# A change to a kernel

A Trainium2 kernel in raw Bass. Each change is traced through the code before it is run; then its result is given, and at the end why.

## The inputs

From the reference program:

~~~python
D_MODEL = 1024
BATCH = 1
SEQ = 512
DEPTH = 2
BLOCK_Q = 128
EPS = 1e-6
NEG_INF = -1e30
ROPE_THETA = 10000.0
MLA_HEADS = 8
MLA_Q_RANK = 256
MLA_KV_RANK = 128
MLA_NOPE = 64
MLA_ROPE = 32
MLA_QK = MLA_NOPE + MLA_ROPE
MLA_V = 64
SB_HEADS = 8
SB_DIM = 64
SB_WIDTH = SB_HEADS * SB_DIM
FOX_HEADS = 16
FOX_DIM = 64
FOX_WIDTH = FOX_HEADS * FOX_DIM
D_FF = ((8 * D_MODEL // 3 + 255) // 256) * 256
EVEN_IN = MLA_Q_RANK + MLA_KV_RANK + MLA_ROPE + 3 * SB_WIDTH
EVEN_OUT = MLA_HEADS * MLA_V + SB_WIDTH
ODD_IN = 3 * FOX_WIDTH + FOX_HEADS
ODD_OUT = FOX_WIDTH
DEPTH_2 = 1
N_MEM = 256
MLSTM_HEADS = 4
MLSTM_HEAD_DIM = D_MODEL // MLSTM_HEADS
MLSTM_DIM = MLSTM_HEADS * MLSTM_HEAD_DIM
MLSTM_CHUNK = 128
CONV_WIDTH = 4
SGU_GROUPS = 8
SGU_GROUP_DIM = D_MODEL // SGU_GROUPS
SGU_DIM = SGU_GROUPS * SGU_GROUP_DIM
SGU_CHUNK = 128
N_BRANCH = 2
IN_WIDTHS = (2 * MLSTM_DIM, MLSTM_DIM, MLSTM_DIM, MLSTM_HEADS, MLSTM_HEADS, SGU_DIM, SGU_DIM, N_BRANCH * D_MODEL)
def setup_inputs(seed=0):
    out = dict(first_inputs(seed))
    for name, value in second_inputs(seed + 1).items():
        if name != "x":
            out[name + "_2"] = value
    return out
def setup_inputs(seed=0):
    import zlib
    import numpy as np
    out = dict(_drawn_inputs(seed))
    spreads = {}
    factors = {'l0_mla_q_a_norm': 3.482,
     'l0_mla_q_norm': 2.677,
     'l0_mla_k_norm': 2.927,
     'norm_mix_g_2': 4.083,
     'b_gate_2': 8.0,
     'conv_b_2': 35.214,
     'mh_norm_g_2': 8.0,
     'sgu_norm_g_2': 5.923,
     'b_s_2': 5.2,
     'norm_x_g_2': 8.0,
     'norm_mem_g_2': 8.0,
     'norm_moe_g_2': 3.078,
     'b_rg_2': 29.988,
     'b_re_2': 19.912,
     'norm_f_g_2': 7.947}
    for name, (base, spread) in spreads.items():
        noise = np.random.default_rng([zlib.crc32(name.encode()), seed]).standard_normal(out[name].shape)
        drawn = base * np.exp(spread * noise) if base else spread * noise
        out[name] = __import__('jax').numpy.asarray(drawn.astype(out[name].dtype))
    for name, factor in factors.items():
        out[name] = (out[name] * factor).astype(out[name].dtype)
    return out
~~~

## The kernel

This version passes the check below. Parts that the changes do not touch are left out, as marked.

~~~python
from contextlib import ExitStack
import numpy as np
import concourse.bass as bass
from concourse import mybir
F32 = mybir.dt.float32
I32 = mybir.dt.int32
F32R = mybir.dt.float32r
U32 = mybir.dt.uint32
ALU = mybir.AluOpType
ACT = mybir.ActivationFunctionType
AX = mybir.AxisListType.X
P = 128
S = 512
NT = S // P
D = 1024
KD = D // P
# ... lines 17 to 42 left out
NE = 32
NGR = 4
EPG = NE // NGR
EF = 512
BL = 64
# ... lines 48 to 53 stand in the diff
class Pair:
    def __init__(self, high, low):
        self.h, self.l, self.high_f = high, low, high.bitcast(F32)
# ... lines 57 to 60 left out
        self.eng, self.sem, self.n = eng, sem, 0
    def mark(self, ins):
        self.n += 1
        ins.then_inc(self.sem, 1)
# ... lines 65 to 69 left out
def two_pi():
    c1 = 201.0 / 32.0
    c2 = float(np.round((2.0 * np.pi - c1) * 2.0**20) / 2.0**20)
    return c1, c2, float(np.float32(2.0 * np.pi - c1 - c2))
def kernel_body(nc, I, out):
# ... lines 75 to 79 left out
    def sem(name):
        return ctx.enter_context(nc.semaphore(name))
    with ctx:
# ... lines 83 to 95 left out
        eidx = sb("eidx", [P, NE])
# ... lines 97 to 112 left out
        ft = sb("ft", [1, 1 + NOVER + NE], I32)
# ... lines 114 to 146 left out
        ps = ctx.enter_context(nc.psum_tensor("ps", [P, NBANK, BANK], F32))
# ... lines 148 to 188 left out
        m_si, m_hb, m_tr, m_hh = sem("m_si"), sem("m_hb"), sem("m_tr"), sem("m_hh")
        m_o, m_ul = sem("m_o"), sem("m_ul")
        g_in = [sem(f"g_in{j}") for j in range(8)]
        g_use = sem("g_use")
        if on(7):
            obuf = nc.dram_tensor("expert_rows", [NROWS, D], F32, kind="Internal").ap()
# ... lines 195 to 245 left out
        def high(eng, p):
# ... lines 247 to 252 left out
            else:
                eng.activation(w.h, raw, ACT.Copy).then_inc(w_hi, 1)
        def low(dve, p):
            raw, _, w, _ = pieces[p]
            dve.wait_ge(w_hi, p + 1)
            dve.tensor_tensor(w.l, raw, w.high_f, ALU.subtract).then_inc(w_lo, 1)
        class Quarters:
# ... lines 260 to 269 left out
            def low(self, dve, p, q):
                raw, _, w, _ = pieces[p]
                dve.wait_ge(w_hi, p + 1)
                dve.tensor_tensor(w.l[:, q, :], raw[:, q, :], w.high_f[:, q, :],
                                  ALU.subtract).then_inc(*((w_lq, 1) if q < 3 else (w_lo, 1)))
# ... lines 275 to 307 left out
        class Groups:
            def __init__(self, n, who):
# ... lines 310 to 314 left out
                for g, k in enumerate(self.who):
                    base[k] += 1
                    self.freed.append((sems[k], base[k]))
# ... lines 318 to 332 left out
        class Norm:
# ... lines 334 to 341 left out
            def chunk_act(self, act, k):
# ... lines 343 to 346 left out
                act.activation(self.turned.h[:, k, :], xT[:, k, :], ACT.Copy, scale=self.g(k)).then_inc(n_hi, 1)
            def chunk_dve(self, dve, k):
# ... lines 349 to 354 left out
                dve.scalar_tensor_tensor(out=self.turned.l[:, k, :], in0=xT[:, k, :], scalar=self.g(k),
                                         in1=self.turned.high_f[:, k, :], op0=ALU.mult, op1=ALU.subtract).then_inc(n_lo, 1)
# ... lines 357 to 377 left out
            def row_pe(self, pe, gr, g):
                pe.wait_ge(n_dg, self.row0 + 1)
                pe.matmul(ps[:, gr.bank(g), :], ones[:, :], sq_row, start=True, stop=True).then_inc(n_bc, 1)
            def row_act(self, act, gr, g):
                act.wait_ge(n_bc, self.row0 + 1)
                act.activation(rxb, ps[:, gr.bank(g), :], ACT.Copy).then_inc(n_rxb, 1)
            def wait_col(self, eng):
                eng.wait_ge(n_rx, self.st0 + 1)
            def wait_row(self, eng):
                eng.wait_ge(n_rxb, self.row0 + 1)
# ... lines 388 to 408 left out
        class Thin(Cols):
# ... lines 410 to 417 left out
            def take_act(self, act, dst):
                self.ready(act, 0)
                act.activation(dst, self.src(0), ACT.Copy).then_inc(t_ev, 1)
# ... lines 421 to 430 left out
        def take_act(act, src, dst, scale=1.0):
            act.activation(dst, src, ACT.Copy, scale=scale).then_inc(ea, 1)
# ... lines 433 to 474 left out
        def out_stage(src, wts, gain, row=True, before=None, ready=None, low_at=A0 + 4096, low_rows=False):
# ... lines 476 to 485 left out
            def place(g):
# ... lines 487 to 502 left out
            def act(act, ch):
                for g in range(8):
# ... lines 505 to 509 left out
                    act.activation(oT[place(g)].h, ps[:, g, :].rearrange("p (k s) -> p k s", k=4),
                                   ACT.Copy).then_inc(ea, 1)
# ... lines 512 to 518 left out
            def dve(dve, ch):
                for g in range(8):
# ... lines 521 to 524 left out
                    dve.tensor_tensor(d.l, ps[:, g, :].rearrange("p (k s) -> p k s", k=4), d.high_f,
                                      ALU.subtract).then_inc(ev, 1)
# ... lines 527 to 571 left out
        def ffn(norm, before, wg, wu, wd, gain, row=True):
# ... lines 573 to 611 left out
            def act(act, ch):
                split.start(act)
                for j, (job, kind, f0) in enumerate(jobs):
# ... lines 615 to 617 left out
                    if kind == "up":
                        for q in range(2):
# ... lines 620 to 623 left out
                            act.activation(sil[:, f % 4, :], scaled[:, f % 2, 0, :], ACT.Silu).then_inc(mida, 1)
                        for q in range(2):
                            f = f0 + q
                            act.wait_ge(midv, sc0 + f + 1)
                            act.activation(gu[:, f - (last_f if f >= last_f else 0), :].h, sil[:, f % 4, :],
                                           ACT.Copy).then_inc(ea, 1)
# ... lines 630 to 634 left out
            def dve(dve, ch):
# ... lines 636 to 651 left out
                def rest(f):
                    dve.wait_ge(ea, hi0 + f + 1)
                    d = gu[:, f - (last_f if f >= last_f else 0), :]
                    dve.tensor_tensor(d.l, sil[:, f % 4, :], d.high_f, ALU.subtract).then_inc(ev, 2)
# ... lines 656 to 683 left out
        class Attention:
# ... lines 685 to 756 left out
            def act_preps(self, act, v):
                for n, (at, done, _, d, gain) in enumerate(self.preps):
                    if at == v:
# ... lines 760 to 762 left out
                        act.activation(d, ps[0:d.shape[0], self.prep_bank, :], ACT.Copy, scale=gain).then_inc(s_pre, 1)
            def act_copy(self, act, u):
                if 0 <= u < self.units:
# ... lines 766 to 769 left out
                    act.activation(self.PT[:, u % 2, 0:L], self.turned(u, 0, L), ACT.Copy).then_inc(s_pe, 1)
# ... lines 771 to 852 left out
        class Columns(Attention):
# ... lines 854 to 895 left out
            def act(self, act):
                for v in range(self.units + 6):
# ... lines 898 to 911 left out
                    if v >= 9 and i == 0:
                        act.wait_ge(s_o, self.o0 + NT * h + NT)
                        for src, d in self.gathered(h):
                            act.activation(d.h, src, ACT.Copy).then_inc(s_oh, 1)
            def dve(self, dve, ch):
                for v in range(self.units + 7):
# ... lines 918 to 933 left out
                    if v >= 10 and i == 0:
                        for n, (src, d) in enumerate(self.gathered(h)):
                            dve.wait_ge(s_oh, self.oh0 + self.tiles * h + n + 1)
                            dve.tensor_tensor(d.l, src, d.high_f, ALU.subtract).then_inc(s_ol, 1)
# ... lines 938 to 1070 left out
        if on(1):
# ... lines 1072 to 1146 left out
            def l0_act(act, ch):
# ... lines 1148 to 1150 left out
                for k in range(KD):
                    if k % 2:
                        act.wait_ge(tr, trx + k + 1)
                        act.activation(xT[:, k, :], ps[:, gx.bank(k), :], ACT.Copy).then_inc(ea, 1)
# ... lines 1155 to 1214 left out
            def l0_dve(dve, ch):
# ... lines 1216 to 1260 left out
                for j in range(3):
                    dve.wait_ge(h_hi, j + 1)
                    d = cqT[:, j, :]
                    dve.scalar_tensor_tensor(out=d.l, in0=ps[:, gr0.bank(RT + j), :],
                                             scalar=cols2[:, QA + j:QA + j + 1], in1=d.high_f, op0=ALU.mult,
                                             op1=ALU.subtract).then_inc(ev, 1)
# ... lines 1267 to 1384 left out
            def sb_copy(act, u):
                if 0 <= u < U0:
# ... lines 1387 to 1390 left out
                    act.activation(PT2[:, u % 2, 0:L], ps[:, 5, 0:L], ACT.Copy).then_inc(b_pe, 1)
# ... lines 1392 to 1399 left out
            def sb_less(dve, ch, u, scanned):
                if 0 <= u < U0:
                    p = Pb2[:, u % 4, 0:causal(u)]
                    ch.wait(scanned)
                    dve.tensor_tensor(p, sb_bank(u), p, ALU.subtract).then_inc(b_w, 1)
# ... lines 1405 to 1415 left out
            def drop_sums(po, u):
                if 0 <= u < U0:
                    dg = T1[:, u % 4, causal(u) - P:causal(u)]
                    po.wait_ge(b_sp, u + 1)
                    po.affine_select(out=dg, in_=dg, compare_op=ALU.is_gt, fill=0.0,
                                     base=0, pattern=[[-1, P]], channel_multiplier=1).then_inc(b_m1, 1)
            def drop_weights(po, u):
                if 0 <= u < U0:
                    dg = Pb2[:, u % 4, causal(u) - P:causal(u)]
                    po.wait_ge(b_w, u + 1)
                    po.affine_select(out=dg, in_=dg, compare_op=ALU.is_gt, fill=NEG,
# ... lines 1427 to 1476 left out
        def load_now(name, dst, src):
            s = sem(name)
            late.append((len(stages), dst, src, s))
            return s, 16
        zeroed = sem("zeroed")
        nothing = maskz[:, 0:256].rearrange("p (o c) -> p o c", o=1).to_broadcast([P, 4, 256])
# ... lines 1483 to 1489 stand in the diff
            FW = 65
            PAIR = 4 * NT * FW
# ... lines 1492 to 1529 left out
            def fp_act(act, ch):
                n = 0
                fsp.start(act)
                for job, R, j in qk_jobs:
# ... lines 1534 to 1536 left out
                    for t in range(NT):
# ... lines 1538 to 1541 left out
                        act.activation(head_rows(R, t, j), job.src(t).rearrange("p (a b c) -> p a b c", b=2, c=64),
                                       ACT.Copy, scale=rx[:, t:t + 1]).then_inc(ea, 1)
# ... lines 1544 to 1636 left out
        if on(5):
# ... lines 1638 to 1676 left out
            def mp_act(act, ch):
# ... lines 1678 to 1697 left out
                for c, job in enumerate(vj):
                    msp.before(act, 5 + c)
                    if c:
                        act.wait_ge(i_ct, 1)
                        act.activation(CTm[0:LH, :], ps[0:LH, rows_mix.bank(23), :], ACT.Copy).then_inc(i_ct, 1)
# ... lines 1703 to 1867 left out
            def mg_act(act, ch):
# ... lines 1869 to 1872 left out
                for j, (job, (_, kind, half, _)) in enumerate(zip(gj, spec)):
# ... lines 1874 to 1891 left out
                    if j == GB + 1:
                        for k in range(KD):
                            act.wait_ge(q_mt, k // 2 + 1)
                            act.activation(memT.h[:, k, :], bank2(MEM + k // 2)[:, NM * (k % 2):NM * (k % 2) + NM],
                                           ACT.Copy, scale=gains[:, 8 * G_MEM + k:8 * G_MEM + k + 1]).then_inc(q_mh, 1)
# ... lines 1897 to 2025 left out
        if on(6):
# ... lines 2027 to 2036 left out
            for c in range(2):
                jobs.append((Cols(gr, (0, 6)[c], low_x, S, [(kpc(wq[:, c * 512:c * 512 + 512]), 0)]),
                             cols_to(xq, c), 1.0, "col"))
            for c in range(2):
                jobs.append((Rows(gr, 10 + 2 * c, memT, MT, [(kpc(wkv[:, D + c * 512:D + c * 512 + 512]), 0)], 512),
# ... lines 2042 to 2059 left out
        if on(7):
            NR = 7
            EX = 28672
# ... lines 2063 to 2070 left out
            HS, US, HB = (at(EX, 8192 + 512 * i, 512) for i in range(3))
            pick = [at(EX, 9728 + P * i, P) for i in range(3)] + [at(RT0, 1792, P)]
            identR = at(EX, 9728, P, dt=F32R)
            OH0 = at(EX, 10112, NT, 4 * BL)
            OH = at(EX, 10112, NT, 4 * BL, dt=F32R)
            OB = [at(EX, 11136 + 512 * i, 512) for i in range(2)]
            HT = at(RT0, 0, 4, P)
            XB = at(RT0, 512, KD, BL)
            KEPT = [maskz[:, :], at(RT0, 512, 512)]
            eq = at(RT0, 1024, NT, P)
            OH1 = at(RT0, 1536, NT, BL, dt=F32R)
# ... lines 2082 to 2085 left out
            XT = [chunks_of(actT, i) for i in range(2)]
# ... lines 2087 to 2093 left out
            hits = early_work(944, NOVER, NE)
            T4 = early_work(1456, NT, NGR)
            GO = early_work(1472, NT, NGR)
            extra, before_e, shift, row0, limit, place, key, swap, moved, rank_of, tie, to_last, is_last = (
                early_work(1488 + NE * i, NE) for i in range(13))
            top, far = early_work(1904, 1), early_work(1912, 1)
            val = early_work(1920, 1 + NOVER + NE)
            first_rank = early_work(1968, NT, 4)
            rowi, in_last, t8 = st[:, 0:8], st[:, 8:16], st[:, 16:24]
# ... lines 2103 to 2106 left out
            split.w.append(rw)
            gt = Groups(8, "X")
            for g in range(8):
                gt.freed[g] = norm.freed if g == 1 else (None, 0)
            m_lt, m_lg, m_as, m_rk, m_e1, m_e2 = (sem(n) for n in ("m_lt", "m_lg", "m_as", "m_rk", "m_e1", "m_e2"))
            m_xt, m_id, m_sel, m_xn, m_done = (sem(n) for n in ("m_xt", "m_id", "m_sel", "m_xn", "m_done"))
# ... lines 2113 to 2119 stand in the diff
                return v.rearrange("p (a o) -> p a o", o=1).to_broadcast([P, v.shape[1], n])
            def first_of(dve, ch, oh, vals, m, n, tmpv):
                ch(dve.tensor_reduce(m, vals, AX, ALU.max))
                ch(dve.tensor_tensor(oh, vals, b3(m, n), ALU.is_equal))
# ... lines 2124 to 2126 left out
                ch(dve.tensor_tensor(oh, oh, b3(tmpv, n), ALU.is_equal))
            order = [(0, 0), (0, 1)]
            for n in range(LAST - 1):
                order += [(n + 1, 0), (n + 1, 1), (n, 2)]
            order += [(LAST - 1, 2), (LAST, 0), (LAST, 1), (LAST, 2)]
            for n in range(NB, NB + NOVER):
                order += [(n, j) for j in range(3)]
# ... lines 2134 to 2144 stand in the diff
            def loaded(pe, n, j):
                i = place_of[n, j]
                pe.wait_ge(w_raw[i % NR], 16 * (i // NR + 1))
# ... lines 2148 to 2182 left out
            def pair_of(p):
                return slice(2 * BL * p, 2 * BL * p + 2 * BL)
            def pair_pe(pe, p):
# ... lines 2186 to 2188 left out
                for half in range(2):
                    if p:
                        pe.wait_ge(m_fe, half + 1)
# ... lines 2192 to 2196 left out
            def pair_act(act, p):
                for half in range(2):
                    act.wait_ge(m_fs, 2 * p + half + 1)
                    act.activation(XT[0][:, 4 * half:4 * half + 4, pair_of(p)],
                                   ps[:, 2 + half, :].rearrange("p (k c) -> p k c", k=4), ACT.Copy).then_inc(m_fe, 1)
            def select(pe, s):
                g, b = divmod(s, 4)
                bank = 2 + s % 2
                if s < PAIR_STEPS + 2:
                    pe.wait_ge(m_fe, 4)
                else:
                    pe.wait_ge(m_xe, s - PAIR_STEPS - 1)
                if s >= ONE:
                    pe.wait_ge(m_o1, s - ONE + 1)
                    chunks_now, hot, width = range(KD), OH1, BL
                else:
                    pe.wait_ge(m_oh, g)
                    if s == PAIR_STEPS:
                        pe.wait_ge(m_nl, NT)
                    chunks_now, hot, width = range(2 * b, 2 * b + 2), OH, 4 * BL
# ... lines 2217 to 2222 left out
            def selected(act, s):
                g, b = divmod(s, 4)
# ... lines 2225 to 2231 stand in the diff
                else:
                    act.wait_ge(m_gu, NB + s - ONE - 1)
                    to = XV
                act.activation(to, ps[:, 2 + s % 2, :].rearrange("p (k c) -> p k c", k=to.shape[1]),
                               ACT.Copy).then_inc(m_xe, 1)
            def hot_rows(dve, ch, out, first_row, width, s0):
                ch(dve.tensor_scalar(near, rowi, 1.0 - first_row, None, ALU.add))
                wide = [P, NT, width]
                ch(dve.tensor_tensor(eq[:, :, 0:width],
                                     rank1[:, 0:width].rearrange("p (o s) -> p o s", o=1).to_broadcast(wide),
                                     near[:, 0:NT].rearrange("p (t o) -> p t o", o=1).to_broadcast(wide), ALU.is_equal))
                for t in range(NT):
                    m = dve.scalar_tensor_tensor(out=out[:, t, s0:s0 + width], in0=rank1[:, 0:width],
                                                 scalar=near[:, NT + t:NT + t + 1], in1=eq[:, t, 0:width],
                                                 op0=ALU.is_equal, op1=ALU.add)
# ... lines 2247 to 2249 left out
            def choose(dve, ch, g):
                if g == 1:
                    dve.wait_ge(m_fs, 4)
                else:
                    dve.wait_ge(m_sx, 4 * g - PAIR_STEPS)
                    dve.wait_ge(*((m_o1, 1) if g == 2 else (m_oh, g - 1)))
                ch(hot_rows(dve, ch, OH, 4 * g * BL, 2 * BL, 0))
                hot_rows(dve, ch, OH, (4 * g + 2) * BL, 2 * BL, 2 * BL).then_inc(m_oh, 1)
            def choose_one(dve, ch, s):
                if s == ONE:
                    dve.wait_ge(m_oh, 1)
                else:
                    dve.wait_ge(m_sx, s - PAIR_STEPS)
                    dve.wait_ge(*((m_oh, GROUPS - 1) if s == ONE + 1 else (m_o1, s - ONE)))
                hot_rows(dve, ch, OH1, (NE + s - ONE) * BL, BL, 0).then_inc(m_o1, 1)
            def router_act(act, ch):
                act.activation(identR[:, :], ident[:, :], ACT.Copy).then_inc(m_id, 1)
                act.wait_ge(mm, rw.m0 + 1)
                norm.wait_col(act)
                for t in range(NT):
                    act.wait_ge(m_xt, t + 1)
                    b = 2 + 2 * (t % 3)
                    act.activation(xn[:, t], ps[:, b:b + 2, :].rearrange("p b c -> p (b c)").rearrange(
                        "p (s k) -> p k s", k=KD), ACT.Copy, scale=rx[:, t:t + 1]).then_inc(m_xn, 1)
# ... lines 2274 to 2276 left out
            def router_dve(dve, ch):
                norm.sums_dve(dve, gt, 1)
# ... lines 2279 to 2287 stand in the diff
                dve.wait_ge(m_lg, 1)
                norm.wait_col(dve)
# ... lines 2290 to 2299 left out
                ch.mark(dve.tensor_tensor(T4, G, b3(gm_, NGR), ALU.subtract))
                ch(dve.tensor_scalar(GO, GO, 1.0, 1e30, ALU.subtract, ALU.mult))
# ... lines 2302 to 2311 left out
                dve.tensor_tensor(s1[:, 5, :], m2, m1, ALU.subtract).then_inc(m_e1, 1)
# ... lines 2313 to 2315 left out
                wide = [P, 4 * NT, BL]
                dve.tensor_tensor(OH0.rearrange("p t (b s) -> p (t b) s", s=BL),
                                  rank1[:, 0:BL].rearrange("p (o s) -> p o s", o=1).to_broadcast(wide),
                                  first_rank.rearrange("p t b -> p (t b)").rearrange("p (a o) -> p a o", o=1
                                                                                    ).to_broadcast(wide),
                                  ALU.is_equal).then_inc(m_sel, 1)
                cnt = ps[:, 0, P:P + NE]
                magic = 1.5 * 2.0 ** 23
                ch(dve.tensor_scalar(extra, cnt, 1.0 / BL, -1.0 / BL - 0.5 + 0.5 / BL, ALU.mult, ALU.add))
                ch(dve.tensor_scalar(extra, extra, magic, magic, ALU.add, ALU.max))
                ch.mark(dve.scalar_tensor_tensor(out=key, in0=extra, scalar=magic, in1=tie,
                                                 op0=ALU.subtract, op1=ALU.add))
                ch(dve.tensor_scalar(extra, extra, magic, None, ALU.subtract))
                ch(dve.scalar_tensor_tensor(out=key, in0=key, scalar=1.0, in1=rank_of, op0=ALU.min, op1=ALU.mult))
                ch(dve.tensor_reduce(top, key, AX, ALU.max))
                ch(dve.tensor_scalar(swap, key, top, None, ALU.is_equal))
                ch.mark(dve.tensor_tensor_reduce(moved, swap, to_last, 1.0, 0.0, ALU.mult, ALU.add, far))
                ch(dve.scalar_tensor_tensor(out=key, in0=extra, scalar=1.0, in1=swap, op0=ALU.min, op1=ALU.mult))
                ch.mark(dve.tensor_tensor(place, eidx[:, :], moved, ALU.add))
                ch(dve.tensor_tensor(extra, extra, key, ALU.subtract))
# ... lines 2336 to 2346 stand in the diff
                ch(dve.tensor_scalar(shift, shift, float(BL), float(NE * BL), ALU.mult, ALU.add))
                ch(dve.tensor_tensor(T1, T1, shift.rearrange("p (o e) -> p o e", o=1).to_broadcast([P, NT, NE]),
# ... lines 2349 to 2354 left out
                ch(dve.tensor_reduce(rowi, T32, AX, ALU.add))
# ... lines 2356 to 2362 left out
                wide = [1, NOVER, NE]
                ch.mark(dve.tensor_scalar(val[0:1, 0:1], before_e[0:1, NE - 1:NE], 1.0, None, ALU.add))
                ch.mark(dve.tensor_copy(val[0:1, 1 + NOVER:1 + NOVER + NE], place[0:1, :]))
                ch(dve.tensor_tensor(h1, before_e[0:1, :].rearrange("p (o c) -> p o c", o=1).to_broadcast(wide),
                                     rank1[0:1, 0:NOVER].rearrange("p (q o) -> p q o", o=1).to_broadcast(wide),
                                     ALU.is_lt))
                ch(dve.tensor_reduce(val[0:1, 1:1 + NOVER], h1, AX, ALU.add))
                ch(dve.tensor_scalar(val[0:1, 1:1 + NOVER], val[0:1, 1:1 + NOVER], NE - 1.0, None, ALU.min))
                dve.tensor_copy(ft[0:1, :], val[0:1, :]).then_inc(m_done, 1)
# ... lines 2372 to 2389 stand in the diff
                    loaded(pe, n, j)
# ... lines 2391 to 2432 stand in the diff
                    pe.wait_ge(m_hh, n)
                else:
                    pe.wait_ge(m_hz, 1)
                for j in range(4):
                    m = pe.transpose(ps[:, 1, j * P:j * P + P], HB.rearrange("p (s k) -> p k s", k=4)[:, j, :],
                                     ident[:, :])
                m.then_inc(m_tr, 1)
            def turned_copy(act, n):
# ... lines 2441 to 2484 stand in the diff
                for j in range(4):
                    m = pe.transpose(ps[:, 0, j * P:j * P + P], xT[:, 4 * c + j, t * P:t * P + P], ident[:, :])
                m.then_inc(y_tr, 1)
            def turned_back(act, i):
                t, c = divmod(i, 2)
                act.wait_ge(y_tr, i + 1)
                act.activation(xT[:, 4 * c:4 * c + 4, t * P:t * P + P],
                               ps[:, 0, :].rearrange("p (k s) -> p k s", k=4), ACT.Copy).then_inc(y_ev, 1)
            def last_rows(dve, ch):
# ... lines 2494 to 2503 stand in the diff
                ch(halves(gate_last))
                ch(dve.tensor_scalar(t8, rowi, -1.0, NROWS - 1.0, ALU.mult, ALU.add))
                ch(dve.tensor_tensor(t8, t8, in_last, ALU.mult))
                ch(dve.tensor_tensor(t8, t8, rowi, ALU.add))
                ch(dve.tensor_copy(rowg[:, :], t8))
                for t in range(NT):
                    m = dve.tensor_scalar(pick[t], ident[:, :], row_last[:, t:t + 1], None, ALU.mult)
                m.then_inc(m_lr, 1)
            def rows_to_all(pe):
                pe.wait_ge(m_lr, 1)
                pe.wait_ge(y_ev, 2 * NT)
                for t in range(NT):
                    m = pe.matmul(ps[:, 0, t * P:t * P + P], ones[:, :], pick[t], start=True, stop=True)
                m.then_inc(m_bc, 1)
            def picks(dve):
                dve.wait_ge(m_bc, 1)
                for t in range(NT):
                    m = dve.tensor_scalar(pick[t], ps[:, 0, t * P:t * P + P], slot_at, None, ALU.is_equal)
                m.then_inc(m_sl, 1)
            def over(eng, body):
                n_over = eng.value_load(ft[0:1, 0:1], min_val=0, max_val=NOVER + 1)
                with ExitStack() as nest:
                    for q in range(NOVER):
                        nest.enter_context(eng.If(n_over > q + 1))
                        body(q, NB + q)
# ... lines 2529 to 2531 left out
            def ex_pe(pe, ch):
                router_pe(pe)
                pair_pe(pe, 0)
                gate_up(pe, 0)
                for n in range(NB):
                    if n + 1 < LAST:
                        gate_up(pe, n + 1)
# ... lines 2539 to 2541 left out
                    for s in steps_at.get(n, ()):
                        select(pe, s)
                    if 0 <= n - BACK < 2 * NT:
                        turn_back(pe, n - BACK)
                    if n == BACK + 2 * NT:
# ... lines 2547 to 2560 stand in the diff
                pair_act(act, 0)
                for t in range(NT):
                    act.activation(XH[:, t], xn[:, t], ACT.Copy).then_inc(m_nh, 1)
                gated_act(act, 0)
                act.wait_ge(m_done, 1)
                for n in range(NB):
# ... lines 2567 to 2569 left out
                    for s in steps_at.get(n, ()):
                        selected(act, s)
                    if n + 1 < LAST:
                        gated_act(act, n + 1)
                    (store if n < LAST else keep)(act, n)
# ... lines 2575 to 2581 stand in the diff
                    turned_copy(act, n)
                    store(act, n)
                over(act, body)
            def ex_dve(dve, ch):
                router_dve(dve, ch)
                dve.memset(HB[BL:P, :], 0.0).then_inc(m_hz, 1)
                gated(dve, 0)
                for n in range(NB):
                    if n == 0:
                        dve.wait_ge(m_fs, 4)
                        for t in range(NT):
                            dve.wait_ge(m_nh, t + 1)
# ... lines 2594 to 2603 stand in the diff
                    if n == BACK + 2 * NT - 1:
                        last_rows(dve, ch)
                    if n == BACK + 2 * NT + 1:
                        picks(dve)
                dve.wait_ge(m_done, 1)
                def body(q, n):
                    choose_one(dve, ch, ONE + 1 + q)
# ... lines 2611 to 2625 left out
                v = ss[:, t:t + 1]
                ch(po.tensor_scalar(v, v, 1.0 / D, EPS, ALU.mult, ALU.add))
                po.tensor_tensor(v, v, nhalf[:, :], ALU.pow).then_inc(rsd, 1)
# ... lines 2629 to 2636 stand in the diff
                        po.indirect_dma_start(
                            out=gbuf[2 * t + k], out_offset=None, in_=obuf,
                            in_offset=bass.IndirectOffsetOnAxis(ap=rowg[:, k * NT + t:k * NT + t + 1], axis=0),
# ... lines 2640 to 2673 left out
                        act.wait_ge(ssd, ss5 + t)
                    act.activation(in_turn(fsq), tile_of(t), ACT.Square, accum_out=ss[:, t:t + 1]).then_inc(ssd, 1)
# ... lines 2676 to 2686 stand in the diff
        def run(eng, which, chain):
            ch = Chain(eng, chain)
# ... lines 2689 to 2700 left out
        @block.tensor
        def _(pe):
            run(pe, 0, phase)
        @block.scalar
        def _(act):
            run(act, 1, ach)
        @block.vector
        def _(dve):
            run(dve, 2, vch)
        @block.gpsimd
        def _(po):
            run(po, 3, pch)
        @block.sync
        def _(sp):
# ... lines 2715 to 2720 left out
            for c, (loads, kt, n, _) in enumerate(chunks):
# ... lines 2722 to 2733 left out
                if FIRST_ZERO <= c < FIRST_ZERO + len(blocks_to_zero):
                    if c == FIRST_ZERO:
                        sp.wait_ge(c_id, 1)
                    table, n = blocks_to_zero[c - FIRST_ZERO]
                    sp.dma_start(table[n * P:n * P + P, :].rearrange("p (a c) -> p a c", c=256),
                                 nothing).then_inc(zeroed, 16)
            assert len(chunks) >= FIRST_ZERO + len(blocks_to_zero)
            if on(7):
                def load(i, e):
                    n, j = order[i]
                    src = I[("w1_2", "w3_2", "w2_2")[j]][0, bass.ds(e, 1)].rearrange("o (p k) c -> p (o k) c", p=P)
                    if i >= NR:
                        last_n, kind = order[i - NR]
                        sp.wait_ge(m_dn if kind == 2 else m_gu, last_n + 1)
                    sp.dma_start(raw_matrix(n, j), src).then_inc(w_raw[i % NR], 16)
# ... lines 2749 to 2751 left out
                for i in range(3 * NB):
# ... lines 2753 to 2757 left out
                    if n not in at_turn:
                        if n_over is None:
                            sp.wait_ge(m_done, 1)
                            n_over = sp.value_load(ft[0:1, 0:1], min_val=0, max_val=NOVER + 1)
                        at_turn[n] = expert_of(sp, NOVER + n)
                    load(i, at_turn[n])
                with ExitStack() as nest:
                    for q in range(NOVER):
                        nest.enter_context(sp.If(n_over > q + 1))
                        e = expert_of(sp, q)
                        for j in range(3):
                            load(3 * (NB + q) + j, e)
# ... lines 2770 to 2797 left out
~~~

## The check

Each version is built for the chip and then run in the instruction-level simulator with its race detector on. The run must end, and the outputs must be finite and agree with the reference within bounds. A version can fail by a data race, a semaphore race, a deadlock, NaN or inf, wrong values, a read of memory that it has not written, or a refusal by the build. The simulator fills memory that was never written with NaN and refuses most reads of bytes that still belong to an earlier tile.

## Change 1, to the kernel above

~~~diff
--- before.py
+++ after.py
@@ -48,6 +48,7 @@
 NB = NE
 LAST = NE - 1
 FIXED = 4
+TWICE = 16
 NOVER = 15
 NROWS = 3200
 START, END = 1, 7
@@ -1483,7 +1484,7 @@
         FIRST_ZERO = 10
         blocks_to_zero = []
         if on(7):
-            blocks_to_zero = [(obuf, n) for n in range(LAST * BL // P, NROWS // P)]
+            blocks_to_zero = [(obuf, n) for n in range(NE * BL // P, NROWS // P)]
         if on(2):
             norm, split = ffn(norm, split, I["l0_w_gate"], I["l0_w_up"], I["l0_w_down"], G_A1, False)
         if on(3):
@@ -2113,7 +2114,7 @@
             y_tr, y_ev, m_lr, m_bc, m_sl = (sem(n) for n in ("y_tr", "y_ev", "m_lr", "m_bc", "m_sl"))
             m_fs, m_fe, m_nh, m_nl = (sem(n) for n in ("m_fs", "m_fe", "m_nh", "m_nl"))
             m_oh, m_sx, m_xe, m_o1 = (sem(n) for n in ("m_oh", "m_sx", "m_xe", "m_o1"))
-            m_gu, m_lgt, m_hz, m_dn = (sem(n) for n in ("m_gu", "m_lgt", "m_hz", "m_dn"))
+            m_gu, m_hz, m_dn = (sem(n) for n in ("m_gu", "m_hz", "m_dn"))
             m_st = [sem("m_st0"), sem("m_st1")]
             w_raw = w_moe + [sem(f"w_raw{i}") for i in range(NS, NR)]
             def b3(v, n):
@@ -2134,11 +2135,25 @@
             place_of = {m: i for i, m in enumerate(order)}
             PAIR_STEPS, GROUPS = 4, NE // 4
             ONE = PAIR_STEPS * GROUPS
-            steps_at = {1: [4, 5], 2: [6, 7], LAST - 3: [ONE]}
-            for n in range(3, ONE - 5):
-                steps_at[n] = [n + 5]
+            steps_at = {n: [] for n in range(NB)}
+            for s in range(PAIR_STEPS, ONE):
+                g = s // 4
+                n = s - 5 if g <= TWICE // 4 else s - 6
+                steps_at[max(n, {1: 1 + s % 4 // 2, TWICE // 4 + 1: TWICE - 1}.get(g, n))].append(s)
+            steps_at[LAST - 5].append(ONE)
             def block_of(n):
-                return n if n < NB else n + 1
+                return n if n <= TWICE else n + 1
+            def turn_of(block):
+                return block if block <= TWICE else block - 1
+            o_after, st_after, st_done = [], [], [0, 0]
+            for n in range(NB + NOVER):
+                o_after.append((o_after[-1] if n else 0) + (2 if n in (TWICE, LAST) else 1))
+                for p in range(2):
+                    if n == TWICE:
+                        st_done[p] += 16
+                    elif n != LAST and n % 2 == p:
+                        st_done[p] += 32
+                st_after.append(tuple(st_done))
             def raw_matrix(n, j):
                 i = place_of[n, j]
                 return raws[i % NR].rearrange("p (k c) -> p k c", c=(EF, EF, D)[j])
@@ -2225,7 +2240,7 @@
                 act.wait_ge(m_sx, s - PAIR_STEPS + 1)
                 if s < ONE:
                     if g > 1 and b == 0:
-                        act.wait_ge(m_gu, 4 * g - 4)
+                        act.wait_ge(m_gu, turn_of(4 * g - 5) + 1)
                     to = XT[g % 2][:, 2 * b:2 * b + 2, :]
                 elif s == ONE:
                     to = XB
@@ -2279,9 +2294,9 @@
                 dve.wait_ge(mm, rw.m0 + 1)
                 dve.tensor_copy(LT[0:NGR + NE, :], ps[0:NGR + NE, 0, :]).then_inc(m_lt, 1)
                 ch.mark(dve.memset(As[:, NT, :], 0.0))
-                ch.mark(dve.tensor_scalar(tie, eidx[:, :], float(LAST), 1.0 / BL, ALU.is_equal, ALU.mult))
-                ch.mark(dve.tensor_scalar(is_last, eidx[:, :], float(LAST), -1.0, ALU.is_equal, ALU.mult))
-                ch.mark(dve.tensor_scalar(to_last, eidx[:, :], -1.0, float(LAST), ALU.mult, ALU.add))
+                ch.mark(dve.tensor_scalar(tie, eidx[:, :], float(TWICE), 1.0 / BL, ALU.is_equal, ALU.mult))
+                ch.mark(dve.tensor_scalar(is_last, eidx[:, :], float(TWICE), -1.0, ALU.is_equal, ALU.mult))
+                ch.mark(dve.tensor_scalar(to_last, eidx[:, :], -1.0, float(TWICE), ALU.mult, ALU.add))
                 ch(dve.tensor_scalar(rank_of, eidx[:, :], 1.0, None, ALU.add))
                 ch.mark(dve.scalar_tensor_tensor(out=rank_of, in0=eidx[:, :], scalar=FIXED - 0.5, in1=rank_of,
                                                  op0=ALU.is_gt, op1=ALU.mult))
@@ -2336,11 +2351,12 @@
                 ch.mark(dve.tensor_tensor_scan(before_e, ones[:, 0:NE], extra, 0.0, ALU.mult, ALU.add))
                 ch(dve.scalar_tensor_tensor(out=place, in0=is_last, scalar=far, in1=place, op0=ALU.mult, op1=ALU.add))
                 ch.mark(dve.tensor_scalar(limit, swap, float(BL), BL + 0.5, ALU.mult, ALU.add))
-                ch.mark(dve.tensor_scalar(row0, place, float(BL), -1.0, ALU.mult, ALU.add))
+                ch(dve.scalar_tensor_tensor(out=moved, in0=place, scalar=TWICE + 0.5, in1=place, op0=ALU.is_gt, op1=ALU.add))
+                ch.mark(dve.tensor_scalar(row0, moved, float(BL), -1.0, ALU.mult, ALU.add))
                 ch(dve.tensor_tensor(shift, before_e, extra, ALU.subtract))
                 ch.mark(dve.tensor_tensor(ROW, RK, row0.rearrange("p (o e) -> p o e", o=1).to_broadcast([P, NT, NE]),
                                           ALU.add))
-                ch(dve.tensor_tensor(shift, shift, place, ALU.subtract))
+                ch(dve.tensor_tensor(shift, shift, moved, ALU.subtract))
                 ch.mark(dve.tensor_tensor(T1, RK, limit.rearrange("p (o e) -> p o e", o=1).to_broadcast([P, NT, NE]),
                                           ALU.is_gt))
                 ch(dve.tensor_tensor(shift, shift, swap, ALU.subtract))
@@ -2372,18 +2388,24 @@
             def ex_po(po, ch):
                 norm.root_po(po)
             def gate_up(pe, n):
-                if n < 4:
-                    pe.wait_ge(m_fe, 2 * (n // 2) + 2)
+                block = block_of(n)
+                if block < 4:
+                    pe.wait_ge(m_fe, 2 * (block // 2) + 2)
                     x = XT[0]
-                elif n < NB:
-                    pe.wait_ge(m_xe, 4 * (n // 4))
-                    x = XT[n // 4 % 2]
+                elif block < NE:
+                    pe.wait_ge(m_xe, 4 * (block // 4))
+                    x = XT[block // 4 % 2]
+                elif n == LAST:
+                    pe.wait_ge(m_xe, ONE - PAIR_STEPS + 1)
+                    x = XB
                 else:
                     pe.wait_ge(m_xe, ONE - PAIR_STEPS + 2 + n - NB)
                     x = XV
-                s0 = n % 4 * BL if n < NB else 0
-                if n > LAST:
+                s0 = block % 4 * BL if block < NE else 0
+                if n == TWICE + 1 or n >= NB:
                     pe.wait_ge(m_hb, n)
+                elif n == TWICE:
+                    pe.wait_ge(m_si, n)
                 elif n > 1:
                     pe.wait_ge(m_si, n - 1)
                 for j in range(2):
@@ -2391,42 +2413,33 @@
                 w = [raw_matrix(n, j) for j in range(2)]
                 for k in range(KD):
                     for j in range(2):
-                        m = pe.matmul(ps[j * BL:j * BL + BL, 4 + n % 2, :], x[:, k, s0:s0 + BL], w[j][:, k, :],
-                                      start=(k == 0), stop=(k == KD - 1), tile_position=(0, j * BL))
+                        if n == TWICE:
+                            m = pe.matmul(ps[:, 4 + j, :], x[:, k, s0:s0 + 2 * BL], w[j][:, k, :],
+                                          start=(k == 0), stop=(k == KD - 1))
+                        else:
+                            m = pe.matmul(ps[j * BL:j * BL + BL, 4 + n % 2, :], x[:, k, s0:s0 + BL], w[j][:, k, :],
+                                          start=(k == 0), stop=(k == KD - 1), tile_position=(0, j * BL))
                 m.then_inc(m_gu, 1)
-            def gate_up_last(pe):
-                pe.wait_ge(m_xe, ONE - PAIR_STEPS + 1)
-                pe.wait_ge(m_si, LAST)
-                x = [XT[LAST // 4 % 2][:, :, LAST % 4 * BL:LAST % 4 * BL + BL], XB]
-                for j in range(2):
-                    loaded(pe, LAST, j)
-                    w = raw_matrix(LAST, j)
-                    for k in range(KD):
-                        for h in range(2):
-                            m = pe.matmul(ps[h * BL:h * BL + BL, 5 - j, :], x[h][:, k, :], w[:, k, :],
-                                          start=(k == 0), stop=(k == KD - 1), tile_position=(0, h * BL))
-                    m.then_inc((m_lgt, m_gu)[j], 1)
             def gated_act(act, n):
                 act.wait_ge(m_gu, n + 1)
                 if n:
                     act.wait_ge(m_hb, n)
+                if n == TWICE:
+                    act.activation(HS, ps[:, 4, :], ACT.Silu).then_inc(m_si, 1)
+                    return
                 act.activation(US[0:BL, :], ps[BL:P, 4 + n % 2, :], ACT.Copy).then_inc(m_ul, 1)
                 act.activation(HS[0:BL, :], ps[0:BL, 4 + n % 2, :], ACT.Silu).then_inc(m_si, 1)
-            def gated_act_last(act):
-                act.wait_ge(m_lgt, 1)
-                act.wait_ge(m_hb, LAST)
-                act.activation(HS, ps[:, 5, :], ACT.Silu).then_inc(m_si, 1)
             def gated(dve, n):
-                dve.wait_ge(m_ul, n + 1 if n < LAST else n)
+                if n != TWICE:
+                    dve.wait_ge(m_ul, n + 1 if n < TWICE else n)
                 dve.wait_ge(m_si, n + 1)
                 if n:
                     dve.wait_ge(m_tr, n)
-                dve.tensor_tensor(HB[0:BL, :], HS[0:BL, :], US[0:BL, :], ALU.mult).then_inc(m_hb, 1)
-            def gated_last(dve):
-                dve.wait_ge(m_si, NB)
-                dve.wait_ge(m_gu, NB)
-                dve.wait_ge(m_tr, LAST)
-                dve.tensor_tensor(HB, ps[:, 4, :], HS, ALU.mult).then_inc(m_hb, 1)
+                if n == TWICE:
+                    m = dve.tensor_tensor(HB, ps[:, 5, :], HS, ALU.mult)
+                else:
+                    m = dve.tensor_tensor(HB[0:BL, :], HS[0:BL, :], US[0:BL, :], ALU.mult)
+                m.then_inc(m_hb, 1)
             def turn(pe, n):
                 pe.wait_ge(m_hb, n + 1)
                 if n:
@@ -2441,44 +2454,51 @@
                 act.wait_ge(m_tr, n + 1)
                 if n:
                     act.wait_ge(m_dn, n)
-                r = slice(0, P if n == LAST else BL)
+                r = slice(0, P if n == TWICE else BL)
                 act.activation(HT[:, :, r], ps[:, 1, :].rearrange("p (k s) -> p k s", k=4)[:, :, r],
                                ACT.Copy).then_inc(m_hh, 1)
             def down(pe, n):
                 pe.wait_ge(m_hh, n + 1)
-                if n > 1:
-                    pe.wait_ge(m_o, n - 1 if n < LAST else max(n, NB + 1) if n > LAST else n)
+                if n in (TWICE, TWICE + 1):
+                    pe.wait_ge(m_o, o_after[n - 1])
+                elif n > 1:
+                    pe.wait_ge(m_o, o_after[n - 2])
                 loaded(pe, n, 2)
                 w = raw_matrix(n, 2)
                 for k in range(4):
                     for c in range(2):
                         v = w[:, k, c * 512:c * 512 + 512]
-                        if n == LAST:
+                        if n == TWICE:
                             m = pe.matmul(ps[:, 6 + c, :], HT[:, k, :], v, start=(k == 0), stop=(k == 3))
                         else:
                             m = pe.matmul(ps[c * BL:c * BL + BL, 6 + n % 2, :], HT[:, k, 0:BL], v,
                                           start=(k == 0), stop=(k == 3), tile_position=(0, c * BL))
                 m.then_inc(m_dn, 1)
-            def nth_store(n):
-                return n if n < LAST else n - 1
             def store(act, n):
-                i = nth_store(n)
+                p = n % 2
                 act.wait_ge(m_dn, n + 1)
-                if i > 1:
-                    act.wait_ge(m_st[i % 2], 32 * (i // 2))
-                act.activation(OB[i % 2], ps[:, 6 + n % 2, :], ACT.Copy).then_inc(m_o, 1)
-                act.wait_ge(m_o, n + 1 if n < LAST else n + 2)
+                if n == TWICE:
+                    for c in range(2):
+                        act.wait_ge(m_st[c], st_after[n - 1][c])
+                        act.activation(OB[c], ps[:, 6 + c, :], ACT.Copy).then_inc(m_o, 1)
+                    act.wait_ge(m_o, o_after[n])
+                    for c in range(2):
+                        act.dma_start(obuf[n * BL:n * BL + 2 * BL, c * 512:c * 512 + 512], OB[c]).then_inc(m_st[c], 16)
+                    return
+                if n > 1:
+                    act.wait_ge(m_st[p], st_after[n - 1][p])
+                act.activation(OB[p], ps[:, 6 + p, :], ACT.Copy).then_inc(m_o, 1)
+                act.wait_ge(m_o, o_after[n])
                 r = slice(block_of(n) * BL, block_of(n) * BL + BL)
                 for c in range(2):
-                    act.dma_start(obuf[r, c * 512:c * 512 + 512], OB[i % 2][c * BL:c * BL + BL, :]
-                                  ).then_inc(m_st[i % 2], 16)
+                    act.dma_start(obuf[r, c * 512:c * 512 + 512], OB[p][c * BL:c * BL + BL, :]).then_inc(m_st[p], 16)
             def stored(po, n):
-                i = nth_store(n)
-                po.wait_ge(m_st[i % 2], 32 * (i // 2 + 1))
+                for p in range(2):
+                    po.wait_ge(m_st[p], st_after[n][p])
             def keep(act, n):
                 act.wait_ge(m_dn, n + 1)
                 for h in range(2):
-                    act.activation(KEPT[h], ps[:, 6 + h, :], ACT.Copy).then_inc(m_o, 1)
+                    act.activation(KEPT[h][0:BL, :], ps[h * BL:h * BL + BL, 6 + n % 2, :], ACT.Copy).then_inc(m_o, 1)
             def turn_back(pe, i):
                 t, c = divmod(i, 2)
                 pe.wait_ge(*((y_ev, i) if i else (m_done, 1)))
@@ -2494,10 +2514,10 @@
                 def halves(out):
                     return dve.tensor_tensor(out, t8[:, 0:NT], t8[:, NT:2 * NT], ALU.add)
                 ch.mark(dve.tensor_reduce(slot_at, tri[:, :], AX, ALU.add))
-                ch(dve.tensor_scalar(t8, rowi, LAST * BL - 0.5, None, ALU.is_gt))
-                ch(dve.scalar_tensor_tensor(out=in_last, in0=rowi, scalar=LAST * BL + P - 0.5, in1=t8,
+                ch(dve.tensor_scalar(t8, rowi, NE * BL - 0.5, None, ALU.is_gt))
+                ch(dve.scalar_tensor_tensor(out=in_last, in0=rowi, scalar=NE * BL + BL - 0.5, in1=t8,
                                             op0=ALU.is_lt, op1=ALU.mult))
-                ch(dve.tensor_scalar(t8, rowi, -1.0, float(LAST * BL + P), ALU.mult, ALU.add))
+                ch(dve.tensor_scalar(t8, rowi, -1.0, float(NE * BL + P), ALU.mult, ALU.add))
                 ch(dve.tensor_tensor(t8, t8, in_last, ALU.mult))
                 ch(halves(row_last))
                 ch(dve.tensor_tensor(t8, rinv[:, 0:2 * NT], in_last, ALU.mult))
@@ -2547,14 +2567,14 @@
                         rows_to_all(pe)
                     down(pe, n)
                     if n + 1 == LAST:
-                        gate_up_last(pe)
+                        gate_up(pe, LAST)
                 pe.wait_ge(m_done, 1)
                 def body(q, n):
                     select(pe, ONE + 1 + q)
                     gate_up(pe, n)
                     turn(pe, n)
                     down(pe, n)
-                    pe.wait_ge(m_o, n + 2)
+                    pe.wait_ge(m_o, o_after[n])
                 over(pe, body)
             def ex_act(act, ch):
                 router_act(act, ch)
@@ -2575,7 +2595,7 @@
                     if 0 <= n - BACK < 2 * NT:
                         turned_back(act, n - BACK)
                     if n + 1 == LAST:
-                        gated_act_last(act)
+                        gated_act(act, LAST)
                 def body(q, n):
                     selected(act, ONE + 1 + q)
                     gated_act(act, n)
@@ -2594,10 +2614,8 @@
                             dve.tensor_tensor(XL[:, t], xn[:, t], XH[:, t].bitcast(F32), ALU.subtract).then_inc(m_nl, 1)
                         choose(dve, ch, 1)
                         choose_one(dve, ch, ONE)
-                    if n + 1 < LAST:
+                    if n + 1 < NB:
                         gated(dve, n + 1)
-                    if n + 1 == LAST:
-                        gated_last(dve)
                     for s in steps_at.get(n, ()):
                         if s % 4 == 3 and s + 1 < ONE:
                             choose(dve, ch, s // 4 + 1)
@@ -2629,8 +2647,7 @@
             def fin_po(po, ch):
                 po.wait_ge(m_done, 1)
                 over(po, lambda q, n: stored(po, n))
-                for n in (LAST - 2, LAST - 1):
-                    stored(po, n)
+                stored(po, LAST - 1)
                 po.wait_ge(m_lr, 1)
                 for t in range(NT):
                     for k in range(2):
@@ -2676,11 +2693,11 @@
             last_x = (xsd, u5)
             last_stage = len(stages)
             def fin_pe(pe, ch):
-                pe.wait_ge(m_o, NB + 1)
+                pe.wait_ge(m_o, o_after[LAST])
                 pe.wait_ge(m_sl, 1)
                 for t in range(NT):
                     for c in range(2):
-                        m = pe.matmul(ps[:, 2 * t + c, :], pick[t], KEPT[c], start=True, stop=True)
+                        m = pe.matmul(ps[:, 2 * t + c, :], pick[t][0:BL, :], KEPT[c][0:BL, :], start=True, stop=True)
                     m.then_inc(tr, 1)
             stage(fin_pe, fin_act, fin_dve, fin_po)
         block = ctx.enter_context(nc.Block())
~~~

### Trace

**Step 1. Inventory, in diff order.**
- `TWICE = 16` is new.
- Zeroed blocks of `obuf` now begin at 16 (was 15).
- Semaphore `m_lgt` is dropped.
- `steps_at` is rebuilt. `block_of` is altered. `turn_of`, `o_after` and `st_after` are new.
- `selected` has a new `m_gu` target.
- `tie`, `is_last` and `to_last` aim at 16.
- `moved` is rewritten and feeds `row0` and `shift`.
- `gate_up`, `gated_act` and `gated` take a double turn 16 (banks 4 and 5, HS, US, HB), and the `_last` forms go.
- `turned_copy`, `down`, `store`, `stored` and `keep` change (HT, banks 6 and 7, OB, `m_o`, `m_st`, KEPT).
- `last_rows` thresholds move to `NE*BL`.
- The drivers call the plain forms for LAST. `fin_po` and `fin_pe` have new targets and 64-row operands.

**Step 2. Zeroing.** 25-16=9 blocks cover rows 2048..3199. Rows 1984..2047 are block 31, which turn 30 now stores (`block_of(30)`=31). Block 32 is kept and not stored, and its rows are zeroed. The redirect row NROWS-1=3199 is zeroed too. The printed lines show no wait on `zeroed`. The printed producer uses `len(blocks_to_zero)`; nothing visible fixes 10.

**Step 3. steps_at by hand.**
- g=1 gives 1:[4,5], 2:[6,7].
- s=8..19 give turns 3..14.
- s=20..23: s-6 is 14..17, raised to 15, so turns 15,15,16,17.
- s=24..31 give 18..25. ONE=32 goes to turn 26.

Order is ascending, so the `m_xe` counts (step s gives s-3) hold. Group readiness:
- Group 4 is complete at turn 14, and `gate_up(16)` is issued in trip 15.
- Group 5 is complete at 17; block 20 is turn 19, issued in trip 18.
- Group 6 is complete at 21; block 24 is turn 23, issued in trip 22.
- Group 7 is complete at 25; block 28 is turn 27, issued in trip 26.
- XB gives `m_xe` 29, and `gate_up(31)` waits for 32-4+1=29.

**Step 4. Is XT overwritten early?** `turn_of(4*g-5)+1` gives:
- g=5: block 15, value 16.
- g=6: block 19, turn 18, value 19.
- g=7: block 23, turn 22, value 23.

Each is the last reader of that XT half. Step 24 sits in trip 18, and `gate_up(18)` was issued in trip 17, so no cycle forms. `choose(5)` runs in trip 14, `choose(6)` in 17 and `choose(7)` in 21. Each waits for `m_sx` of steps selected by that same trip, before the PE needs `m_oh` one trip later. With two steps in trip 15, select(21) uses bank 3 and waits `m_xe`>=16, i.e. step 19 evacuated.

**Step 5. Router arithmetic.** If expert e is swapped, far=16-e. Place[e]=16, and place[16]=16-(16-e)=e, an involution. With no overflow, tie makes key[16]=17/64 the maximum and far=0.

`moved = place + (place>16.5)` maps places 17..31 to blocks 18..32. Overflow rows become 64*moved-1+RK+64*(before-moved-swap)+2048:
- A plain expert's 65th row lands at block 33+before.
- The swapped expert's 129th (31+before, plus 128) lands there too.

`block_of(32)`=33 and `hot_rows` for ONE+1 starts at (32+1)*64, so they agree.

Is `moved` safe to reuse? Its old reader, `place`, is followed by `ch(...extra...)`. The new write itself is under `ch(`, before `row0` and `shift` read it. The body of `Chain` is partly omitted, but `ch(` against `ch.mark(` is the waiting form everywhere in the printed router. The far end of `before_e`, used for n_over, is untouched.

**Step 6. gate_up banks.**
- n=16 writes banks 4 and 5 with 128 output partitions; s0=0 and columns 0..127 are blocks 16 and 17. It waits `m_si`>=16, so turns 14 and 15 are evacuated.
- n=17 uses bank 5, which DVE reads in `gated(16)`, and waits `m_hb`>=17, exactly that product.
- n=18 uses bank 4, read by Silu, and waits `m_si`>=17.
- n=31 uses bank 5 and waits 30, turn 29's.
- n=32 waits `m_hb`>=32.

The two accumulation groups of turn 16 lie in separate banks. The PSUM page of the Trainium skill says a `first_mm` clears bits only in its own bank and written quadrants, so the interleaved starts do no harm.

**Step 7. gated chain.** Does DVE read bank 5 before it is complete? `gated(16)` waits `m_si`>=17. ACT issued that Silu after `m_gu`>=17, which rides on the last matmul (k=7, j=1, bank 5). The tensor engine page states that MATMULs complete in program order, so both banks are complete.

`m_ul`: turns 0..15 give 16 and turn 17 gives 17, matching `n`. Turn 31 gives 31.

HB rows 64..127 keep finite turn-16 data afterwards. The transposes yield columns 64..127, but `turned_copy` takes 0:64. The product has one PSUM input and one SBUF input, which is legal on DVE.

Around the double turn:
- ACT trip 15 runs selected(20), selected(21), gated_act(16), store(15).
- PE trip 15 runs gate_up(16) first, then the selects.
- `gated(16)` needs `m_tr`>=16 from turn(15). `gate_up(17)` in trip 16 needs that product.

No circular wait appears. Lines 2539-2541 and 2567-2569 are omitted.

**Step 8. down and store.** o_after: 15→16, 16→18, 17→19, 30→32, 31→34, 32→35.
- down(16) on banks 6 and 7 waits 16.
- down(17) on bank 7 waits 18.
- down(18) on bank 6 waits 18.
- down(31) waits o_after[29]=31, and down(33) waits 34, after `keep`.

st_after[15]=(256,256). Store 16 waits both, then adds 16 to each: (272,272). Turn 17 waits 272 on parity 1 and goes to 304. LAST adds nothing. Every wait in `store` equals the complete total of DMAs already issued on that semaphore, and the next increment follows ACT's own wait, so a partial count from another DMA cannot satisfy it. The DMA page's warning about two DMAs sharing one semaphore concerns partial totals; these are full.

The store writes rows 1024..1151 by column halves, matching blocks 16 and 17.

**Step 9. Last turn.** In trip 30, PE runs down(30), then gate_up(31). ACT runs store(30), then gated_act(31). DVE's `n + 1 < NB` runs gated(31). The load order (30,2),(31,0),(31,1),(31,2) matches.

`keep` reads bank 7: half h on partitions 64h goes to `KEPT[h][0:BL]`. KEPT[1] overlaps XB (both at RT0 512), but `m_dn`>=32 follows gate_up(31), XB's only reader.

row_last=2176-row=128-slot, the same range of offsets as before. in_last admits 64 slots. `pick[t][0:BL]` against `KEPT[c][0:BL]` contracts only written partitions. Block 32 has one expert, so a token hits it at most once and `halves` sums safely.

**Step 10. Finish.** `fin_pe` waits 34, the true count of 15 single turns after turn 16's 18 plus the two of `keep`. `stored(30)` covers both parities, and overflow turns are waited for first inside `over`. The first overflow `selected` waits `m_gu`>=32, which LAST reaches with a single increment.

**Step 11. Weighing.** No fault survives. The riskiest new access is the DVE read of bank 5 in turn 16 beside gate_up(17). `pe.wait_ge(m_hb, n)` closes its reuse, and the `m_gu`→`m_si` chain closes its read. What remains is the omitted lines: any wait on `zeroed` and any other use of `m_o`. The forecast is a pass.

Verdict before the run: it passes the check (chance of passing: 85 in 100).

### Result

The version passed the check. It also gave the right result on a Trainium2 chip.

## Why change 1 passed

A near version deadlocked:

~~~text
DeadlockException: Deadlock detected!
simulate(): machine quiescent with 37 timeline(s) still parked — deadlock:
  core 0 I-11373: parked on SemWait { wait: SyncWait { sync_type: semaphore, id: 238, ant_name: Some("m_oh"), wait_mode: sem_ge_imm, wait_value: Some(5), wait_reg: None }, receive_overhead_ns: 29 }
  core 0 I-16927: pa
~~~

From that version to this one:

~~~diff
--- before.py
+++ after.py
@@ -2138,7 +2138,8 @@
             steps_at = {n: [] for n in range(NB)}
             for s in range(PAIR_STEPS, ONE):
-                n = s - 5 if s // 4 <= TWICE // 4 else s - 6
-                steps_at[max(n, 1 + s // 6)].append(s)
-            steps_at[TWICE + 6].append(ONE)
+                g = s // 4
+                n = s - 5 if g <= TWICE // 4 else s - 6
+                steps_at[max(n, {1: 1 + s % 4 // 2, TWICE // 4 + 1: TWICE - 1}.get(g, n))].append(s)
+            steps_at[LAST - 5].append(ONE)
             def block_of(n):
                 return n if n <= TWICE else n + 1
~~~

The easiest place to break was the trip that holds a group's first selection step. On DVE, `choose(5)` follows `gated(15)` in trip 14, since step 19 is there. In the near version `n = s - 5 if s // 4 <= TWICE // 4 else s - 6` gives step 20 trip 14 as well, so trip 14 held steps 19 and 20.

That closes a cycle. PE `select(20)` waits `pe.wait_ge(m_oh, g)` with g=5. The fifth increment comes from `choose(5)`, behind `gated(15)`. That product needs `gated_act(15)`, which ACT issues after `selected(20)`, and `selected(20)` waits for `select(20)`.

The message's wait on `m_oh` for 5 fits it; the engine is not printed, so PE `select(20)` is likely.

Here `TWICE // 4 + 1: TWICE - 1` lifts step 20 to trip 15, where step 21 already was, so ACT trip 14 runs only `selected(19)` before `gated_act(15)`. Groups 2, 6 and 7 start at trips 3, 18 and 22, after steps 7, 23 and 27 at 2, 17 and 21.

The near version also put `ONE` in trip 22 beside step 28: `select(32)` waits `m_xe` 27, with at most 25 increments possible before it, and steps 29 to 31 come later on PE (not run). `steps_at[LAST - 5].append(ONE)` places it in trip 26, after step 31. The rule comes from the code: each engine issues its trip in order.

The trace in hindsight. Step 4 decided it: `choose(5)` runs in trip 14 and the PE needs its `m_oh` "one trip later". It did not spell out that `gated(15)` stands before `choose(5)`, which is what makes a same-trip step fatal. Step 10 is false: "15 single turns after turn 16's 18 plus the two of `keep`". Turns 17 to 30 are 14 singles, and 18+14+2=34; the wait of 34 itself is right. Step 9's "the same range of offsets as before" is too wide: with 64 slots admitted, 128-slot runs from 65 to 128, where the 128 slots before gave 1 to 128. Step 11 named the bank 5 read as the riskiest access; the near run shows the step placement was the fragile point. Steps 2 and 7 rested partly on left-out lines (whether they hold any wait on `zeroed`, the call of `turn` and other parts of the driver loops), and step 5 on the partly hidden `Chain`. The pass settles those doubts for the simulator, and the chip run gave the right result.

To carry over. When a schedule table for several engines is shifted, check for each group that its first step lies in a later trip than the step that triggers its producer, with each engine's order inside the trip written out.
